# A change to a kernel

A Trainium2 kernel in raw Bass. Each change is traced through the code before it is run; then its result is given, and at the end why.

## The inputs

From the reference program:

~~~python
D_MODEL = 1024
BATCH = 1
SEQ = 256
DEPTH = 2
GRID_W = 64
HEAD_DIM = 128
ATTN_WIDTH = D_MODEL
N_HEADS = ATTN_WIDTH // HEAD_DIM
N_KV_HEADS = 2
GROUP = N_HEADS // N_KV_HEADS
KV_WIDTH = N_KV_HEADS * HEAD_DIM
Q_BLOCK = 128
ROPE_THETA = 10000.0
ROPE_HALF = HEAD_DIM // 2
POOL_WINDOWS = (2, 4, 8, 16)
N_POOL_GROUPS = 4
POOL_WIDTH = D_MODEL // 2
POOL_GROUP_DIM = POOL_WIDTH // N_POOL_GROUPS
IN_COLS = ATTN_WIDTH + 2 * KV_WIDTH + POOL_WIDTH + 2 * D_MODEL
N_PEER_HEADS = 8
PEER_QUERY_DIM = 512
SUBKEY_DIM = PEER_QUERY_DIM // 2
N_KEYS = 128
N_EXPERTS = N_KEYS * N_KEYS
PEER_TOPK = 16
TOKEN_BLOCK = 128
N_ADA = 6
EPS = 1e-6
DEPTH_2 = 4
N_MIXERS = 3
HEAD_DIM_2 = 64
ROT_DIM = HEAD_DIM_2 // 4
ROPE_THETA_2 = 500000.0
NORM_EPS = 1e-6
D_FF = 4 * D_MODEL
DIFF_HEADS = D_MODEL // (2 * HEAD_DIM_2)
DIFF_QK_WIDTH = DIFF_HEADS * 2 * HEAD_DIM_2
DIFF_V_DIM = 2 * HEAD_DIM_2
DIFF_IN = 2 * DIFF_QK_WIDTH + DIFF_HEADS * DIFF_V_DIM
DENSE_Q_BLOCK = 128
MOBA_TOPK = 3
def setup_inputs(seed=0):
    out = dict(first_inputs(seed))
    for name, value in second_inputs(seed + 1).items():
        if name != "x":
            out[name + "_2"] = value
    return out
def setup_inputs(seed=0):
    import zlib
    import numpy as np
    out = dict(_drawn_inputs(seed))
    spreads = {}
    factors = {'q_norm_w': 8.0,
     'k_norm_w': 8.0,
     'pool_scale': 2.972,
     'mlp_norm_g_2': 3.204,
     'diff_lam_q2_2': 4.059,
     'diff_subln_g_2': 3.852,
     'swa_b_in_2': 25.668,
     'swa_sinks_2': 18.377,
     'final_norm_g_2': 7.86}
    for name, (base, spread) in spreads.items():
        noise = np.random.default_rng([zlib.crc32(name.encode()), seed]).standard_normal(out[name].shape)
        drawn = base * np.exp(spread * noise) if base else spread * noise
        out[name] = __import__('jax').numpy.asarray(drawn.astype(out[name].dtype))
    for name, factor in factors.items():
        out[name] = (out[name] * factor).astype(out[name].dtype)
    return out
~~~

## The kernel

This version passes the check below. Parts that the changes do not touch are left out, as marked.

~~~python
from contextlib import ExitStack
import concourse.bass as bass
import numpy as np
from concourse import mybir
F32 = mybir.dt.float32
F32R = mybir.dt.float32r
I32 = mybir.dt.int32
U32 = mybir.dt.uint32
ALU = mybir.AluOpType
ACT = mybir.ActivationFunctionType
AX = mybir.AxisListType.X
P = 128
D = 1024
S = 256
NT = S // P
KC = D // P
UC = 512
RING = 4
RING2 = 2
NPC = 4
DEPTH = 2
# ... lines 22 to 42 left out
SWA_UNITS = [(D, 256), (0, UC), (UC, 256), (UC + 256, 256)]
# ... lines 44 to 47 left out
COFF = {}
# ... lines 49 to 53 left out
def const_table():
    t = np.zeros((P, CW), np.float32)
    def put(name, a):
        lo, hi = COFF[name]
# ... lines 58 to 71 left out
    for w in POOL_WINDOWS:
        lo = np.clip(tok - w // 2, 0, S)
        hi = np.clip(tok + w // 2, 0, S)
# ... lines 75 to 112 left out
class Counts:
    def __init__(self, ring=RING):
        self.ring = ring
# ... lines 116 to 125 left out
        self.slot = [0] * ring
    def next_slot(self):
        s = self.unit % self.ring
# ... lines 129 to 131 left out
FIRST_UNITS = ([(("ada", 4), 2), (("in", 1), 1), (("ada", 5), 3), (("in", 2), 0), (("ada", 6), 2),
                (("in", 3), 1), (("ada", 7), 3), (("in", 4), 0), (("in", 5), 1), (("ada", 8), 2), (("in", 6), 0),
                (("ada", 9), 3), (("in", 7), 1)])
LATER_UNITS = [(("o", 0), 0), (("o", 1), 1), (("w", 0), 2), (("w", 1), 3)]
NMIX = 4
DENSE_AT = {2: 1, 3: 2, 4: 3}
SOON_AT = {1: 1, 2: 2, 3: 3}
SWA_HIGH_AT = {13: 0, 15: 1, 16: 2, 17: 3}
# ... lines 140 to 147 stand in the diff
ASKED = {1: 2, 2: 3, 4: 4, 6: 5, 8: 6, 10: 7}
SUM_AT = {u: q for q, u in enumerate(SUMS)}
def unit_table():
    at, n = {}, [0] * RING
# ... lines 152 to 156 left out
FIRST_ADA = [("ada", n) for n in range(4, 10)]
INS1 = ["x", "c", "ada_w", "ada_b", "norm_mix_w", "w_in", "q_norm_w", "k_norm_w", "w_attn_o",
# ... lines 159 to 164 left out
def program(nc, T, out):
    with ExitStack() as ctx:
        def sb(name, shape, dt=F32):
            return ctx.enter_context(nc.sbuf_tensor(name, shape, dt))
        def sem(name):
            return ctx.enter_context(nc.semaphore(name))
        ctx.enter_context(nc.allow_non_contiguous_dma(reason="small parameter vectors"))
        const = sb("const", [P, CRES])
        def cst(name):
            lo, hi = COFF[name]
            return const[:, lo:hi]
# ... lines 176 to 179 left out
        xT = sb("xT", [P, KC, S])
# ... lines 181 to 183 left out
        proj = sb("proj", [P, NT, 4096])
        ring_at = nc.sbuf_base
        ring = sb("ring", [P, RING, KC, UC])
# ... lines 187 to 192 left out
        cact = sb("cact", [P, KC])
# ... lines 194 to 197 left out
        pr = sb("pr", [P, 2, NT, S])
# ... lines 199 to 222 left out
        psT = ctx.enter_context(nc.psum_tensor("psT", [P, 2, 512], F32))
        psS = ctx.enter_context(nc.psum_tensor("psS", [P, 2, 512], F32))
# ... lines 225 to 273 left out
        def query_weights(h):
            return ring[:, query_slot(h), :, :] if h else query0
        def idx_at(cb):
            return psS[:, 0, 32 * (cb % 2):32 * (cb % 2) + TOPK]
        def w_at(cb):
# ... lines 279 to 287 stand in the diff
        bias_row = vbuf[:, 0:2, :].rearrange("p a d -> p (a d)")
        def split_tensor(name, shape, at):
            return nc.alloc_sbuf_tensor_at(name, shape, F32R, offset=at)
# ... lines 291 to 295 left out
        def raw_unit(slot):
            if slot < 2:
                return ring[:, slot, :, :].rearrange("p k n -> p (k n)")
            return vbuf[:, 4 * slot - 8:4 * slot - 4, :].rearrange("p b d -> p (b d)")
        def xT_full(g):
            buf = (pr, pT)[g // 2][:, :, :, :].rearrange("p a b s -> p (a b) s")
# ... lines 302 to 306 left out
        def rl(b):
            return proj[:, 1, b * 1024:(b + 1) * 1024]
        def raw_piece(slot, p, kind, w):
            if kind == "block":
                return ring[:, slot, :, p * P:(p + 1) * P]
            return ring[:, slot, :, :].rearrange("p k n -> p (k n)")[:, p * w:(p + 1) * w]
# ... lines 313 to 315 left out
        s_const = sem("const_loaded")
        s_c = sem("c_loaded")
        s_wide = sem("wide_params_loaded")
# ... lines 319 to 329 stand in the diff
        q_ld = [sem(f"query_slot_loaded{i}") for i in range(2)]
        s_masks = sem("masks_loaded")
        s_par = sem("params_loaded")
        s_poolw = sem("pool_weights_loaded")
        ld = [sem(f"ring_slot_loaded{i}") for i in range(RING)]
        x_ready = sem("x_ready")
        n_sq = sem("norm_squares")
        n_rec = sem("norm_reciprocal")
        n_rstd = sem("norm_rstd")
# ... lines 339 to 346 left out
        s_ada = sem("ada_done")
        acc_ready = sem("ada_partial_sums_ready")
# ... lines 349 to 369 left out
        sk_ld = [sem(f"sub_keys_loaded{i}") for i in range(2)]
        sk_done = sem("sub_keys_transposed")
# ... lines 372 to 389 left out
        it_done = sem("indices_by_pair_done")
        it_used = sem("indices_by_pair_copied")
# ... lines 392 to 416 left out
        achain = sem("act_step")
        pchain = sem("pool_step")
        s_out = sem("output_stored")
# ... lines 420 to 426 stand in the diff
                   merged_ready, x0_ready, rec0_ready, rstd0_ready, ps0_done, ps0_used, sk_done, sk_used, q_done, q_used, ps_done, ps_used,
                   idx_ready, u_free, v_free, h_ready, xr_ready, gate_ready, gelu_ready,
                   s_m8, ri_ready, it_done, it_used, rw_ready, wt_done, wst_ready,
# ... lines 430 to 441 left out
        def _(sp):
            def unit(u, src, *free):
# ... lines 444 to 448 left out
                sp.dma_start((raw_unit(slot) if u[0] == "in" or u in FIRST_ADA else ring[:, slot, :, :].rearrange("p k n -> p (k n)"))
                             .rearrange("p (k n) -> p k n", k=KC), src).then_inc(ld[slot], 16)
            def cols_of(w, lo, n):
                return w.rearrange("(k p) n -> p k n", p=P)[:, :, lo:lo + n]
            sp.dma_start(cact[:, :], T["c"].rearrange("a (k p) -> p (a k)", p=P)).then_inc(s_c, 16)
            for n in range(NMIX):
                sp.dma_start(ring[:, n, :, :], cols_of(T["ada_w"][0], n * UC, UC)).then_inc(pre_ld[n], 16)
            sp.dma_start(x[:, :, :], T["x"][0].rearrange("(t p) d -> p t d", p=P)).then_inc(s_const, 16)
            sp.dma_start(const[:, :], T["consts"][:, 0:CRES]).then_inc(s_const, 16)
            sp.wait_ge(pre_acc, 1)
            def first_unit(w):
                for p in range(NPC):
                    sp.dma_start(ring[:, 0, 2 * p:2 * p + 2, :], cols_of(w, 0, UC)[:, 2 * p:2 * p + 2, :]).then_inc(in0_ld[p], 16)
# ... lines 462 to 468 left out
            for l in range(DEPTH):
                sp.dma_start(prow[0:48, :], T["ada_b"][l].rearrange("(r j) -> r j", j=P)).then_inc(s_par, 16)
                sp.dma_start(prow[48:56, :], T["norm_mix_w"][l].rearrange("(r j) -> r j", j=P)).then_inc(s_par, 16)
                sp.dma_start(prow[56:64, :], T["norm_ffn_w"][l].rearrange("(r j) -> r j", j=P)).then_inc(s_par, 16)
                sp.dma_start(prow[64:72, :], T["c"].rearrange("a (r j) -> (a r) j", j=P)).then_inc(s_par, 16)
                sp.dma_start(prow[72:76, :], T["pool_scale"][l].rearrange("(r j) -> r j", j=P)).then_inc(s_par, 16)
                def w_in(n, *free):
                    unit(("in", n), cols_of(T["w_in"][l], n * UC, UC), *free)
                def ada(n, *free):
# ... lines 478 to 485 left out
                sp.dma_start(wrow[:, 0, :], T["q_norm_w"][l].rearrange("(a d) -> a d", a=1).to_broadcast([P, HD1])).then_inc(s_wide, 16)
                sp.dma_start(wrow[:, 1, :], T["k_norm_w"][l].rearrange("(a d) -> a d", a=1).to_broadcast([P, HD1])).then_inc(s_wide, 16)
                sp.dma_start(mixw[:, :, :], T["pool_mix_w"][l].rearrange("g c d -> c g d")).then_inc(s_wide, 16)
# ... lines 489 to 492 left out
                for g in range(2):
                    lo = (3 * g + 2) * D
                    sp.dma_start(rowb[:, g, :], T["ada_b"][l][lo:lo + D].rearrange("(a d) -> a d", a=1).to_broadcast([P, D])).then_inc(s_wide, 16)
# ... lines 496 to 498 left out
                ada(7, *summed(5))
                w_in(4, *split(2))
                w_in(5, *split(3))
                ada(8, *summed(6))
                w_in(6, *split(4))
                ada(9, *summed(7))
                w_in(7, *split(5))
                unit(("o", 0), cols_of(T["w_attn_o"][l], 0, UC), *split(6))
                unit(("o", 1), cols_of(T["w_attn_o"][l], UC, UC), *split(7))
                sp.wait_ge(*summed(8))
                sp.dma_start(poolw, T["w_pool_o"][l].rearrange("(k p) n -> p k n", p=P)).then_inc(s_poolw, 16)
                unit(("w", 0), cols_of(T["w_out"][l], 0, UC), lin_done, 8)
                unit(("w", 1), cols_of(T["w_out"][l], UC, UC))
                def query_load(h):
# ... lines 513 to 547 stand in the diff
                    query_load(h)
                    if h > 3:
                        sp.wait_ge(sk_done, h - 1)
                    keys_load(h)
# ... lines 552 to 554 left out
                first_unit(T["w_in"][l + 1] if l + 1 < DEPTH else T["diff_w_in_2"][0])
                if l + 1 == DEPTH:
                    for name in ("causal", "band"):
                        sp.dma_start(cst(name), T["consts"][:, COFF[name][0]:COFF[name][1]]).then_inc(s_masks, 16)
# ... lines 559 to 568 left out
            for i, m in enumerate(MIXERS2):
# ... lines 570 to 578 left out
                def unit2(src, kc=KC, cols=UC):
# ... lines 580 to 583 left out
                    sp.dma_start(dst.rearrange("p (k n) -> p k n", k=kc), src).then_inc(ld[slot], 16)
                for n, (lo, cols) in enumerate(units):
# ... lines 586 to 589 left out
                    if i == 0 and n == 1:
                        sp.wait_ge(x_done, 2 * DEPTH + 2)
# ... lines 592 to 600 left out
                with sp.Fori(0, 3) as r:
                    for k, src in enumerate((down[2 * r], up[2 * r + 2], down[2 * r + 1], up[2 * r + 3])):
# ... lines 603 to 605 left out
                        sp.dma_start(dst.rearrange("p (k n) -> p k n", k=KC if k % 2 else 4), src).then_inc(ld[at], 16)
# ... lines 607 to 614 left out
        def _(pe):
# ... lines 616 to 622 left out
            def tr_all(C, buf):
                for k in range(0, KC, 2):
                    tr_group(C, [buf[:, t, (k + b) * P:(k + b + 1) * P] for b in range(2) for t in range(NT)])
# ... lines 626 to 661 left out
            def swa_columns(C, b):
                for n in range(4):
                    blk, t = b + n // 2, n % 2
                    src = xn[:, t, (blk - 8) * P:(blk - 7) * P] if b == 8 else proj[:, t, blk * P:(blk + 1) * P]
# ... lines 666 to 696 left out
            def attention(C, m, v_piece=None, late=None, v_at=DENSE_AT, early=None):
# ... lines 698 to 700 left out
                for i in range(m.nsub + 4):
# ... lines 702 to 705 left out
                    if i < m.nsub:
                        g = C.sc + i
                        qb, kb, lo, hi = m.score_operands(i)
# ... lines 709 to 735 left out
            def values(C, m, o):
# ... lines 737 to 742 left out
                for t in range(NT):
                    mine = [(n, kt) for n, (kt, tt) in enumerate(m.blocks()) if tt == t]
                    for n, kt in mine:
                        mm = pe.matmul(lin[:, g % 2, t * m.width:(t + 1) * m.width],
                                       probsT[:, n * P:(n + 1) * P], proj[:, kt, a:b],
# ... lines 748 to 755 stand in the diff
                mm.then_inc(pre_sum if first else mix_done, 1)
            def ada_sum(n):
                q = SUM_AT["ada", n]
                pe.wait_ge(acc_ready, q + 1)
                acc = ada_acc[:, q % 2, :]
                row = {4: psS[:, 1, :], 5: psT[:, 1, :], 10: psS[:, 1, :], 11: psS[:, 1, :]}
                if n in row:
                    mm = pe.matmul(row[n], ones, acc, start=True, stop=True)
                else:
                    for j in range(4):
                        mm = pe.matmul(psS[:, 0, 4 * n + j:4 * n + j + 1], acc[:, j * P:(j + 1) * P], ones[:, 0:1],
                                       start=True, stop=True)
                mm.then_inc(s_ada, 1)
# ... lines 769 to 772 left out
            for l in range(DEPTH):
                C = Counts()
                pe.wait_ge(s_par, 80)
# ... lines 776 to 785 left out
                for n in range(8):
                    first_linear(C, n, sums_in(n))
                    if n == 4:
                        pe.wait_ge(gate_read, 1)
                        pe.wait_ge(lin_used, 4)
                        for g in range(NPG):
                            for kt in range(NT):
                                lo = COFF["pool"][0] + (g * NT + kt) * S
# ... lines 794 to 797 left out
                    if n == 5:
                        pe.wait_ge(pl_cp, 1)
                        pe.wait_ge(s_wide, 80)
# ... lines 801 to 816 left out
                later = l + 1 < DEPTH
# ... lines 818 to 843 left out
                def out_columns(u):
                    slot, landed = UNIT_AT["w", u]
                    pe.wait_ge(ld[slot], landed)
                    return ring[:, slot, :, :]
                def early_keys(h):
                    pe.wait_ge(sk_ld[h], 16)
# ... lines 850 to 853 left out
                    mm.then_inc(sk_done, 1)
# ... lines 855 to 869 left out
                def query_keys(h):
                    pe.wait_ge(sk_ld[h % 2], 16 * (h // 2 + 1))
# ... lines 872 to 881 left out
                    mm.then_inc(sk_done, 1)
                    pe.wait_ge(q_ld[query_slot(h)], 16 * ((h - 1) // 2 + 1))
# ... lines 884 to 903 left out
                def indices_by_pair(c):
                    pe.wait_ge(ri_ready, c + 1)
                    if c == 1:
                        pe.wait_ge(it_used, 1)
                    pe.matmul(idx_at(c), rep_i[:, c % 2, :], cst("g16"), start=True, stop=True,
                              skip_group_check=True).then_inc(it_done, 1)
                def weights_by_pair(c):
                    pe.wait_ge(rw_ready, c + 1)
                    if c + 1 < NCH:
                        pe.wait_ge(it_used, c + 2)
                    pe.matmul(w_at(c), rep_w, cst("g16"), start=True, stop=True, skip_group_check=True).then_inc(wt_done, 1)
                def expert_sum(c):
                    t = CHUNKS[c][1]
                    last = c >= NCH - NT
                    pe.wait_ge(wst_ready, c + 1)
                    for s in range(NSET):
# ... lines 920 to 922 left out
                        for half in range(2):
                            for b in range(4):
                                mm = pe.matmul(lin[32 * b:32 * b + 32, 2 * half + t, :], wst[:, c % 2, 4 * b + s, :],
                                               vrow(SETROWS * s + b)[:, half * 512:(half + 1) * 512], start=False, stop=last and s == NSET - 1,
# ... lines 927 to 936 left out
                            if s == 1:
                                key_scores(ASKED[c])
                    if c == 0:
# ... lines 940 to 947 stand in the diff
                    pe.wait_ge(ld[slot], landed)
                for k in range(KC):
                    if k % 2 == 0:
# ... lines 951 to 955 left out
                    for u in range(2):
                        mm = pe.matmul(lin[:, u, :], xT[:, k, 0:P], ring[:, u, k, :], start=(k == 0), stop=(k == KC - 1))
# ... lines 958 to 971 left out
                def second_tile_attn(k0, k1):
                    for k in range(k0, k1):
                        mm = pe.matmul(lin[:, 2, :], xT[:, k, P:2 * P], ring[:, 0, k, :], start=(k == 0), stop=(k == KC - 1))
                    if k1 == KC:
                        C.lin += 1
                        mm.then_inc(lin_done, 1)
                pe.wait_ge(s_poolw, 16)
                half_linear(2, 0, mixT, 4, poolw[:, :, 0:UC])
                half_linear(3, 0, mixT, 4, poolw[:, :, UC:2 * UC], first_merged)
                pe.wait_ge(lin_used, lin0 + 2)
                half_linear(0, 0, xT, KC, out_columns(0), second_merged)
# ... lines 983 to 996 stand in the diff
                tile_query(0, 0)
                pe.wait_ge(lin_used, lin0 + 6)
                rows_back(0)
                tile_scores(0, 0)
                second_tile_attn(5, KC)
                pe.wait_ge(lin_used, lin0 + 4)
                half_linear(3, 1, mixT, 4, poolw[:, :, 0:UC])
# ... lines 1004 to 1011 stand in the diff
                pe.wait_ge(ps0_used, 1)
                early_keys(1)
                indices_by_pair(0)
                tr2 = C.tr
                pe.wait_ge(lin_used, lin0 + 10)
                for g in range(2):
                    merged_group(1, g, lin[:, g, :])
                pe.wait_ge(q_ld[0], 16)
# ... lines 1020 to 1025 stand in the diff
                half_linear(2, 1, xT, KC, out_columns(0), merged_copied)
                half_linear(3, 1, xT, KC, out_columns(1))
                pe.wait_ge(lin_done, lin0 + 12)
                pe.sem_inc(v_free, 2)
# ... lines 1030 to 1059 left out
            def row_groups(C, first, used=None):
                if used is None:
                    pe.wait_ge(x_ready, 1)
# ... lines 1063 to 1220 left out
        def _(act):
            chain = [0]
            def link(ins):
                chain[0] += 1
                ins.then_inc(achain, 1)
                act.wait_ge(achain, chain[0])
            def norm(C, layer=None):
                if C.x:
                    act.wait_ge(x_ready, C.x)
# ... lines 1230 to 1232 left out
                for t in range(NT):
                    if t:
                        act.wait_ge(n_sq, 2 * n + 1)
                    elif n:
                        act.wait_ge(n_rstd, n)
                    if layer is not None:
                        wait_loop(act, x_done, 2 * layer + (t + 1), alone=True)
                    act.activation(tokb[:, 0, :], x[:, t, :], ACT.Square, accum_out=st[:, t:t + 1]).then_inc(n_sq, 1)
                act.wait_ge(n_rec, n + 1)
                act.activation(st[:, 4:6], st[:, 2:4], ACT.Sqrt).then_inc(n_rstd, 1)
# ... lines 1243 to 1281 left out
            act.activation(cact[:, :], cact[:, :], ACT.Silu).then_inc(s_cact, 1)
            act.wait_ge(s_const, 32)
            for l in range(DEPTH):
# ... lines 1285 to 1287 left out
                def first_high(n, p):
# ... lines 1289 to 1291 left out
                    elif p == 0:
                        act.wait_ge(ld[slot], landed)
# ... lines 1294 to 1334 left out
                def norm_row(t, ready, rec, rstd):
                    act.wait_ge(*ready)
                    act.activation(tokb[:, t, :], x[:, t, :], ACT.Square, accum_out=st[:, t:t + 1]).then_inc(n_sq, 1)
                    act.wait_ge(*rec)
                    act.activation(st[:, 4 + t:5 + t], st[:, 2 + t:3 + t], ACT.Sqrt).then_inc(rstd, 1)
                def keys_copy(h):
                    act.wait_ge(sk_done, h + 1)
# ... lines 1342 to 1345 left out
                def query_copies(h):
                    keys_copy(h)
                    for half in range(2):
                        act.wait_ge(q_done, 2 * h + half + 1)
                        lo = 2 - 2 * half
                        act.activation(qTx[:, lo:lo + 2, :].rearrange("p a s -> p (a s)"), psS[:, 1, :], ACT.Copy).then_inc(q_used, 1)
# ... lines 1352 to 1397 left out
            def row_squares(C):
                act.wait_ge(x_ready, C.x)
                n = C.norm
                for t in range(NT):
                    if t:
                        act.wait_ge(n_sq, 2 * n + 1)
                    act.activation(tokb[:, 0, :], x[:, t, :], ACT.Square, accum_out=st[:, t:t + 1]).then_inc(n_sq, 1)
                C.norm += 1
            def row_rstd(C, i):
                act.wait_ge(n_rec, C.norm)
                act.activation(st[:, 4:6], st[:, 2:4], ACT.Sqrt).then_inc(n_rstd, 1)
                act.wait_ge(n_rstd, i + 2)
            def high_at(slot, landed, q0, kind, w, first=False, pieces=range(NPC)):
                first_of_all = isinstance(landed, int) and landed == 0
                if pieces[0] == 0 and not first_of_all:
                    wait_loop(act, ld[slot], landed)
                for p in pieces:
                    if first_of_all:
                        act.wait_ge(in0_ld[p], 16 * DEPTH + 16)
# ... lines 1417 to 1430 left out
            def xT_high(C, gains, k0=0, k1=KC, banks=None):
                for k in range(k0, k1, 2):
                    act.wait_ge(tr_done, C.tr + 1)
                    src = psT[:, C.tr % 2, :] if banks is None else banks[k // 2]
# ... lines 1435 to 1529 left out
            act.wait_ge(x_ready, C.x)
# ... lines 1531 to 1533 left out
        def _(dve):
            chain = [0]
            def link(ins):
                chain[0] += 1
                ins.then_inc(dchain, 1)
                dve.wait_ge(dchain, chain[0])
# ... lines 1540 to 1545 left out
            def norm(C, gain_row=None):
                n = C.norm
                dve.wait_ge(n_sq, 2 * n + 2)
                link(dve.tensor_scalar(st[:, 2:4], st[:, 0:2], 1.0 / D, EPS, ALU.mult, ALU.add))
                link(dve.reciprocal(st[:, 2:4], st[:, 2:4]))
                dve.sem_inc(n_rec, 1)
                dve.wait_ge(n_rstd, n + 1)
# ... lines 1553 to 1561 left out
            def row_stats(C):
                dve.wait_ge(n_sq, 2 * C.norm + 2)
                link(dve.tensor_scalar(st[:, 2:4], st[:, 0:2], 1.0 / D, EPS, ALU.mult, ALU.add))
                link(dve.reciprocal(st[:, 2:4], st[:, 2:4]))
                dve.sem_inc(n_rec, 1)
                C.norm += 1
            def tr_copy(C, dst, scale=None, shift=None, bank=None):
                dve.wait_ge(tr_done, C.tr + 1)
                for b in range(2):
                    src = (psT[:, C.tr % 2, :] if bank is None else bank)[:, b * S:(b + 1) * S]
                    if scale is None:
                        ins = dve.tensor_copy(dst(b), src)
                    elif shift is None:
                        ins = dve.tensor_scalar(dst(b), src, scale(b), None, ALU.mult)
                    else:
                        ins = dve.tensor_scalar(dst(b), src, scale(b), shift(b), ALU.mult, ALU.add)
                ins.then_inc(tr_used, 1)
                C.tr += 1
            def tr_all(C, scale=None, shift=None):
                for k in range(0, KC, 2):
                    tr_copy(C, lambda b: xT[:, k + b, :],
                            None if scale is None else (lambda b: scale[:, k + b:k + b + 1]),
                            None if shift is None else (lambda b: shift[:, k + b:k + b + 1]))
            def residual_unit(C, gates, n):
# ... lines 1586 to 1594 left out
                if n == 1:
                    dve.wait_ge(lin_used, C.lin)
                    dve.sem_inc(x_ready, 1)
# ... lines 1598 to 1607 left out
            def residual_half(C, n, ready, row_scale=None):
# ... lines 1609 to 1619 left out
                if n == 1:
                    dve.wait_ge(lin_used, C.lin)
                    dve.sem_inc(x_ready, 1)
# ... lines 1623 to 1633 left out
            def xT_low(C, gains, k0=0, k1=KC, banks=None):
                for k in range(k0, k1, 2):
                    C.xh += 1
                    dve.wait_ge(xh_ready, C.xh)
                    src = psT[:, C.tr % 2, :] if banks is None else banks[k // 2]
# ... lines 1639 to 1738 left out
            def partial_sums(acc, w, ready, half=None):
                if half != 1:
                    link(dve.tensor_scalar(acc, w[0], cact[:, 0:1], None, ALU.mult))
                for k in {None: range(1, KC), 0: range(1, KC // 2), 1: range(KC // 2, KC)}[half]:
                    ins = dve.scalar_tensor_tensor(out=acc, in0=w[k], scalar=cact[:, k:k + 1], in1=acc,
# ... lines 1744 to 1748 left out
            def ada_unit(n, half=None):
                q = SUM_AT["ada", n]
                slot, landed = UNIT_AT["ada", n]
                src = raw_unit(slot).rearrange("p (k n) -> p k n", k=KC)
                if half != 1:
                    dve.wait_ge(ld[slot], landed)
# ... lines 1755 to 1776 stand in the diff
                    dve.wait_ge(s_ada, SUM_AT["ada", 9] + 1)
                sums = psS[:, 0, lo:lo + 16] if a else mix_sums[:, :]
                link(dve.tensor_tensor(modc[:, lo:lo + 16], sums, pcol[:, lo:lo + 16], ALU.add))
                link(dve.tensor_scalar(aff[:, a, :], modc[:, lo + 8:lo + 16], 1.0, None, ALU.add))
                link(dve.tensor_tensor(aff[:, a, :], aff[:, a, :], pcol[:, w:w + 8], ALU.mult))
            def gate_row(a, half, src):
                dve.wait_ge(s_ada, SUM_AT["ada", 6 * a + 4 + half] + 1)
                row = rowb[:, a, half * UC:(half + 1) * UC]
                link(dve.tensor_tensor(row, row, src, ALU.add))
# ... lines 1786 to 1796 left out
            dve.wait_ge(pre_sum, NMIX)
            link(dve.tensor_copy(mix_sums[:, :], psS[:, 0, 256:256 + 4 * NMIX]))
            for l in range(DEPTH):
# ... lines 1800 to 1832 left out
                dve.wait_ge(s_wide, 80)
# ... lines 1834 to 1876 left out
                mod_columns(1, 56)
                for b in (2, 4, 6):
                    gqa_columns(C, GQA, b)
# ... lines 1880 to 1889 stand in the diff
                    dve.tensor_tensor(tokb[:, t, cols], lin[:, bank, :], proj[:, t, 2048 + u * UC:2048 + (u + 1) * UC], ALU.mult).then_inc(lin_used, 1)
                    C.lin += 1
                def pool_gated(t, u, bank):
                    dve.wait_ge(lin_done, C.lin + 1)
                    gate = proj[:, t, 3072 + u * UC:3072 + (u + 1) * UC]
                    dve.tensor_tensor(gate, lin[:, bank, :], gate, ALU.mult).then_inc(lin_used, 1)
                    C.lin += 1
                def merged(t, u):
                    dve.wait_ge(lin_used, C.lin)
                    cols = slice(u * UC, (u + 1) * UC)
                    dve.tensor_tensor(tokb[:, t, cols], tokb[:, t, cols], proj[:, t, 3072 + u * UC:3072 + (u + 1) * UC], ALU.add).then_inc(merged_ready, 1)
                def residual_row(t, u):
# ... lines 1902 to 1906 left out
                    if u == 1:
                        dve.wait_ge(lin_used, C.lin)
                        dve.sem_inc(x_ready if t else x0_ready, 1)
                def norm_row(t):
                    dve.wait_ge(n_sq, 2 + t + 1)
                    link(dve.tensor_scalar(st[:, 2 + t:3 + t], st[:, t:t + 1], 1.0 / D, EPS, ALU.mult, ALU.add))
                    link(dve.reciprocal(st[:, 2 + t:3 + t], st[:, 2 + t:3 + t]))
                    dve.sem_inc(n_rec if t else rec0_ready, 1)
                    dve.wait_ge(*((n_rstd, 2) if t else (rstd0_ready, 1)))
# ... lines 1916 to 1921 left out
                def scaled_columns(t, bank):
                    for g in range(2):
                        dve.wait_ge(tr_done, C.tr + 1)
                        for n in range(4):
                            k = 4 * g + n
                            ins = dve.tensor_scalar(xT[:, k, t * P:(t + 1) * P], bank(g)[:, n * P:(n + 1) * P], aff[:, 1, k:k + 1],
# ... lines 1928 to 1933 left out
                        dve.tensor_copy(tokb[:, t, g * UC:(g + 1) * UC], lin[:, g, :]).then_inc(tr_used, 1)
                        C.tr += 1
                psT_bank = lambda g: psT[:, g, :]
# ... lines 1937 to 1951 stand in the diff
                norm_row(0)
# ... lines 1953 to 1958 stand in the diff
                def top16(src, work, n, v, iu):
                    link(dve.max(v[:, 0:8], src))
                    link(dve.max_index(iu[:, 0:8], v[:, 0:8], src))
                    link(dve.match_replace(work, v[:, 0:8], src, -3e38))
# ... lines 1963 to 2013 left out
                def take_indices(c):
                    dve.wait_ge(it_done, c + 1)
                    dve.tensor_copy(eidxT[:, c % 4, :], idx_at(c)).then_inc(it_used, 1)
# ... lines 2017 to 2041 left out
                def stationaries(c):
# ... lines 2043 to 2046 left out
                    dve.tensor_tensor(wst[:, c % 2, :, :].rearrange("p (b s) n -> p b s n", b=4),
                                      cst("m32").rearrange("p (a s n) -> p a s n", a=1, s=4).to_broadcast(grid),
                                      w_at(c).rearrange("p (b s n) -> p b s n", b=4, s=4).to_broadcast(grid),
                                      ALU.mult).then_inc(wst_ready, 1)
# ... lines 2051 to 2056 stand in the diff
                pool_gated(1, 1, 0)
                gated(1, 1, 1)
                merged(1, 1)
                dve.wait_ge(merged_ready, 4)
# ... lines 2061 to 2072 left out
                if later:
                    dve.wait_ge(mix_done, NMIX)
# ... lines 2075 to 2142 left out
            dve.sem_inc(x_ready, 1)
# ... lines 2144 to 2146 left out
            dve.wait_ge(rope_cs, DEPTH)
            dve.wait_ge(s_masks, 32)
            for i, m in enumerate(MIXERS2):
# ... lines 2150 to 2167 left out
                if m is SWA:
                    dve.wait_ge(s_late, 32)
                    dve.wait_ge(n_rstd, i + 2)
                    def projected(n, done):
                        lo, w = SWA_UNITS[n]
# ... lines 2173 to 2305 left out
            dve.wait_ge(n_rstd, DEPTH2 + 2)
# ... lines 2307 to 2311 left out
        def _(pool):
            table = {"u": T["expert_u"].rearrange("l e d -> (l e) d"), "v": T["expert_v"].rearrange("l e d -> (l e) d")}
            for l in range(DEPTH):
                for n in range(8):
                    slot = UNIT_AT["in", n][0] if n else 0
# ... lines 2317 to 2343 stand in the diff
                        pool.wait_ge(idx_ready, c + 1)
                    if n >= GB:
                        pool.wait_ge(h_ready, n - GB + 4)
# ... lines 2347 to 2353 left out
                def v_rows(q):
                    c, s = q // NSET, q % NSET
                    if s == 0:
                        pool.wait_ge(it_used, c + 1)
# ... lines 2358 to 2400 left out
~~~

## The check

Each version is built for the chip and then run in the instruction-level simulator with its race detector on. The run must end, and the outputs must be finite and agree with the reference within bounds. A version can fail by a data race, a semaphore race, a deadlock, NaN or inf, wrong values, a read of memory that it has not written, or a refusal by the build. The simulator fills memory that was never written with NaN and refuses most reads of bytes that still belong to an earlier tile.

## Change 1, to the kernel above

~~~diff
--- before.py
+++ after.py
@@ -140,8 +140,10 @@
 SPREAD_AT = {3: 1, 6: 2, 9: 3}
 O_HIGH_AT = {5: 0, 7: 1, 9: 2, 12: 3}
 SUMS = [("ada", n) for n in range(4, 12)]
-QUARTERS = 8
-SLABS = NMIX * KC
+QUARTERS = 4 * (2 + NMIX)
+LATE_BUF = [j % 4 if j < 20 else (1, 3)[j % 2] for j in range(QUARTERS)]
+LATE_BEFORE = [max([i for i in range(j) if LATE_BUF[i] == LATE_BUF[j]], default=None) for j in range(QUARTERS)]
+LATE_LANDED = [16 * LATE_BUF[:j + 1].count(LATE_BUF[j]) for j in range(QUARTERS)]
 CHUNKS = [(0, 0), (1, 0), (0, 1), (1, 1)] + [(h, t) for h in range(2, PH) for t in range(NT)]
 NCH = len(CHUNKS)
 ROWS_TAKEN = [1 + sum(CHUNKS[i][1] != CHUNKS[i - 1][1] for i in range(1, c + 1)) for c in range(NCH)]
@@ -279,9 +281,8 @@
             return psS[:, 0, 32 * (cb % 2) + 16:32 * (cb % 2) + 32]
         mixw = sm[:, 0, :, :].rearrange("p t s -> p (t s)").rearrange("p (g n) -> p g n", g=NPG)
         ones = prow[:, :]
-        late_at = [proj[:, t, 2 * UC:4 * UC].rearrange("p (k n) -> p k n", n=UC) for t in range(2)]
-        slab_at = [proj[:, i % 2, (i // 2) * UC:(i // 2 + 1) * UC] for i in range(4)]
-        mix_acc = [cst("causal"), cst("band")]
+        late_at = [proj[:, b % 2, (b // 2) * 2 * UC:(b // 2 + 1) * 2 * UC].rearrange("p (k n) -> p k n", n=UC) for b in range(4)]
+        mix_acc = [cst("causal"), cst("band"), ring[:, 2, 0, :], ring[:, 2, 1, :]]
         mix_sums = modc[:, 0:4 * NMIX]
         ada_acc = rope_t[:, :, :].rearrange("p (a b) n -> p a (b n)", a=2)
         sc2 = xn[:, :, :].rearrange("p t (b n) -> p (t b) n", n=256)
@@ -319,11 +320,9 @@
         pre_ld = [sem(f"first_mix_unit_loaded{i}") for i in range(NMIX)]
         pre_acc = sem("first_mix_partial_sums_ready")
         pre_sum = sem("first_mix_sums_done")
-        late_ld = [sem(f"late_unit_quarter_loaded{i}") for i in range(2)]
+        late_ld = [sem(f"late_unit_quarter_loaded{i}") for i in range(4)]
         late_read = sem("late_unit_quarter_read")
-        slab_ld = [sem(f"next_mix_slab_loaded{i}") for i in range(4)]
-        mix_scaled = sem("next_mix_slab_scaled")
-        mix_step = sem("next_mix_slab_added")
+        mix_acc_ready = sem("next_mix_partial_sums_ready")
         mix_done = sem("next_mix_sum_done")
         gates_read = sem("second_gate_rows_read")
         q0_ld = sem("first_query_weights_loaded")
@@ -420,7 +419,7 @@
         arrive = sem("layer_arrived")
         go = sem("layer_go")
         waits_met = sem("waits_met")
-        cleared = [ld, sk_ld, late_ld, slab_ld, q_ld, [late_read, mix_scaled, mix_step, mix_done, gates_read, q0_ld, s_par, s_wide, s_poolw, x_ready, n_sq, n_rec, n_rstd,
+        cleared = [ld, sk_ld, late_ld, q_ld, [late_read, mix_acc_ready, mix_done, gates_read, q0_ld, s_par, s_wide, s_poolw, x_ready, n_sq, n_rec, n_rstd,
                    xn_ready, tr_done, tr_used, lin_done, lin_used, p_tr, p_col, s_ada,
                    acc_ready, qk_ready, hn_sq, hn_rs, sc_done, sc_used, sm_max,
                    ex_done, pn_done, pt_copied, pt_done, pv_done, pv_used, pl_mm, pl_cp, tok_ready,
@@ -513,35 +512,33 @@
                     sp.dma_start(query_weights(h), cols_of(T["w_query"][l], h * UC, UC)).then_inc(q_ld[query_slot(h)] if h else q0_ld, 16)
                 def keys_load(h):
                     sp.dma_start((pr if h < 2 else skn)[:, h % 2, :, :], T["sub_keys"][l][h].rearrange("q n d -> n q d")).then_inc(sk_ld[h % 2], 16)
-                def late_quarter(j):
-                    if j >= 2:
-                        sp.wait_ge(late_read, j - 1)
-                    k = 2 * (j % 4)
-                    sp.dma_start(late_at[j % 2], cols_of(T["ada_w"][l], (10 + j // 4) * UC, UC)[:, k:k + 2, :]).then_inc(late_ld[j % 2], 16)
-                def slabs(lo, hi):
-                    for i in range(lo, hi) if l + 1 < DEPTH else []:
-                        if i >= 4:
-                            sp.wait_ge(mix_step, i - 3)
-                        sp.dma_start(slab_at[i % 4], cols_of(T["ada_w"][l + 1], (i // KC) * UC, UC)[:, i % KC, :]).then_inc(slab_ld[i % 4], 16)
+                def late_quarters(lo, hi):
+                    for j in range(lo, hi if l + 1 < DEPTH else min(hi, 8)):
+                        if LATE_BEFORE[j] is not None:
+                            sp.wait_ge(late_read, LATE_BEFORE[j] + 1)
+                        n, k = j // 4, 2 * (j % 4)
+                        src = cols_of(T["ada_w"][l], (10 + n) * UC, UC) if n < 2 else cols_of(T["ada_w"][l + 1], (n - 2) * UC, UC)
+                        sp.dma_start(late_at[LATE_BUF[j]], src[:, k:k + 2, :]).then_inc(late_ld[LATE_BUF[j]], 16)
                 sp.wait_ge(tr_used, 4 + 5)
-                slabs(0, 14)
+                late_quarters(0, 2)
                 sp.wait_ge(pv_done, GQA.nout)
-                late_quarter(0)
-                late_quarter(1)
+                late_quarters(2, 4)
                 keys_load(0)
+                late_quarters(4, 8)
                 query_load(0)
                 keys_load(1)
-                for j in range(2, QUARTERS):
-                    late_quarter(j)
-                    slabs(10 + 2 * j, 12 + 2 * j)
-                slabs(26, SLABS)
+                late_quarters(8, 18)
                 sp.wait_ge(s_ada, SUM_AT["ada", 11] + 1)
                 sp.dma_start(m8[:, :], T["consts"][:, CRES:CW]).then_inc(s_m8, 16)
+                late_quarters(18, 23)
                 sp.wait_ge(lin_done, 8 + 7)
                 query_load(1)
+                late_quarters(23, 24)
                 sp.wait_ge(lin_done, 8 + 10)
                 query_load(2)
                 sp.wait_ge(lin_done, 8 + 11)
+                if l + 1 < DEPTH:
+                    sp.wait_ge(mix_done, NMIX)
                 keys_load(2)
                 for h in range(3, PH):
                     sp.wait_ge(q_done, 2 * h - 2)
@@ -748,8 +745,8 @@
                                        start=(kt == 0), stop=(kt == mine[-1][1]))
                 mm.then_inc(pv_done, 1)
             def mix_sum(n, first=False):
-                acc = ada_acc[:, n % 2, :] if first else mix_acc[n % 2]
-                pe.wait_ge(*((pre_acc, n + 1) if first else (mix_step, KC * (n + 1))))
+                acc = ada_acc[:, n % 2, :] if first else mix_acc[n]
+                pe.wait_ge(pre_acc if first else mix_acc_ready, n + 1)
                 for j in range(4):
                     mm = pe.matmul(psS[:, 0, 256 + 4 * n + j:256 + 4 * n + j + 1], acc[:, j * P:(j + 1) * P],
                                    one_col if first else cst("iota")[:, 1:2], start=True, stop=True, skip_group_check=True)
@@ -940,8 +937,6 @@
                         indices_by_pair(2)
                 token_group(0)
                 token_group(1)
-                if later:
-                    mix_sum(0)
                 pe.wait_ge(pv_used, C.out)
                 for u in range(2):
                     slot, landed = UNIT_AT["o", u]
@@ -983,14 +978,12 @@
                 half_linear(1, 0, xT, KC, out_columns(1))
                 pe.wait_ge(sk_used, 1)
                 ada_sum(10)
-                if later:
-                    mix_sum(1)
                 pe.wait_ge(lin_used, lin0 + 3)
-                second_tile_attn(0, 1 if later else 2)
+                second_tile_attn(0, 2)
                 pe.wait_ge(gates_read, 1)
                 ada_sum(11)
                 normed_rows(0, lambda g: psT[:, g, :])
-                second_tile_attn(1 if later else 2, 5)
+                second_tile_attn(2, 5)
                 pe.wait_ge(q0_ld, 16)
                 pe.wait_ge(gates_read, 2)
                 pe.wait_ge(tr_used, C.tr)
@@ -1004,8 +997,8 @@
                 pe.wait_ge(tr_used, C.tr)
                 half_linear(0, 1, mixT, 4, poolw[:, :, UC:2 * UC])
                 if later:
-                    mix_sum(2)
-                    mix_sum(3)
+                    mix_sum(0)
+                    mix_sum(1)
                 half_linear(1, 1, xT, KC, ring[:, 1, :, :])
                 pe.wait_ge(lin_done, lin0 + 9)
                 pe.sem_inc(v_free, 1)
@@ -1020,6 +1013,9 @@
                 pe.wait_ge(sk_used, 2)
                 tile_query(1, 0)
                 tile_scores(1, 0)
+                if later:
+                    mix_sum(2)
+                    mix_sum(3)
                 def merged_copied(k):
                     if k % 4 == 0:
                         pe.wait_ge(tr_used, tr2 + k // 4 + 1)
@@ -1755,22 +1751,24 @@
                     if q >= 2:
                         dve.wait_ge(s_ada, q - 1)
                 partial_sums(ada_acc[:, q % 2, :], [src[:, k, :] for k in range(KC)], acc_ready, half)
-            def late_quarter(j):
-                q = SUM_AT["ada", 10 + j // 4]
-                acc = ada_acc[:, q % 2, :]
-                dve.wait_ge(late_ld[j % 2], 16 * (j // 2 + 1))
-                if j % 4 == 0:
-                    dve.wait_ge(s_ada, q - 1)
-                for b in range(2):
-                    k, w = 2 * (j % 4) + b, late_at[j % 2][:, b, :]
-                    if k == 0:
-                        ins = dve.tensor_scalar(acc, w, cact[:, 0:1], None, ALU.mult)
-                    else:
-                        ins = dve.scalar_tensor_tensor(out=acc, in0=w, scalar=cact[:, k:k + 1], in1=acc, op0=ALU.mult, op1=ALU.add)
-                    link(ins)
-                dve.sem_inc(late_read, 1)
-                if j % 4 == 3:
-                    dve.sem_inc(acc_ready, 1)
+            def late_quarters(lo, hi, last):
+                for j in range(lo, min(hi, last)):
+                    n = j // 4
+                    q = SUM_AT["ada", 10 + n] if n < 2 else None
+                    acc = mix_acc[n - 2] if q is None else ada_acc[:, q % 2, :]
+                    dve.wait_ge(late_ld[LATE_BUF[j]], LATE_LANDED[j])
+                    if j % 4 == 0 and q is not None:
+                        dve.wait_ge(s_ada, q - 1)
+                    for b in range(2):
+                        k, w = 2 * (j % 4) + b, late_at[LATE_BUF[j]][:, b, :]
+                        if k == 0:
+                            ins = dve.tensor_scalar(acc, w, cact[:, 0:1], None, ALU.mult)
+                        else:
+                            ins = dve.scalar_tensor_tensor(out=acc, in0=w, scalar=cact[:, k:k + 1], in1=acc, op0=ALU.mult, op1=ALU.add)
+                        link(ins)
+                    dve.sem_inc(late_read, 1)
+                    if j % 4 == 3:
+                        dve.sem_inc(acc_ready if n < 2 else mix_acc_ready, 1)
             def mod_columns(a, w):
                 lo = 24 * a
                 if a:
@@ -1880,10 +1878,17 @@
                 dve.wait_ge(lin_used, C.lin)
                 attention(C, GQA)
                 dve.wait_ge(pv_used, C.out)
-                tr_all(C)
                 later = l + 1 < DEPTH
-                for j in range(6):
-                    late_quarter(j)
+                late = QUARTERS if later else 8
+                def out_columns(k):
+                    tr_copy(C, lambda b: xT[:, k + b, :])
+                out_columns(0)
+                out_columns(2)
+                late_quarters(0, 1, late)
+                out_columns(4)
+                late_quarters(1, 2, late)
+                out_columns(6)
+                late_quarters(2, 6, late)
                 def gated(t, u, bank):
                     dve.wait_ge(lin_done, C.lin + 1)
                     cols = slice(u * UC, (u + 1) * UC)
@@ -1937,15 +1942,16 @@
                 lin_bank = lambda g: lin[:, g, :]
                 gated(0, 0, 0)
                 gated(0, 1, 1)
-                late_quarter(6)
-                late_quarter(7)
+                late_quarters(6, 8, late)
                 pool_gated(0, 0, 2)
                 merged(0, 0)
                 row_columns(0, 0, psT_bank)
                 pool_gated(0, 1, 3)
                 merged(0, 1)
                 row_columns(0, 1, psT_bank)
+                late_quarters(8, 11, late)
                 residual_row(0, 0)
+                late_quarters(11, 14, late)
                 residual_row(0, 1)
                 gate_row(1, 0, psS[:, 1, :])
                 dve.sem_inc(gates_read, 1)
@@ -1953,6 +1959,7 @@
                 gate_row(1, 1, psS[:, 1, :])
                 dve.sem_inc(gates_read, 1)
                 scaled_columns(0, psT_bank)
+                late_quarters(14, 20, late)
                 rows_back(0)
                 dve.wait_ge(merged_ready, 2)
                 dve.sem_inc(u_free, 4)
@@ -2051,6 +2058,7 @@
                 dve.wait_ge(s_m8, 16)
                 for step in range(4):
                     topk_part(0, step)
+                late_quarters(20, 24, late)
                 gated(1, 0, 2)
                 pool_gated(1, 0, 3)
                 merged(1, 0)
@@ -2317,27 +2325,6 @@
                     pool.wait_ge(hi_ready, NPC * n + NPC)
                     pool.tensor_tensor(part(3, 1, "flat", D), raw_unit(slot)[:, 3 * D:4 * D], part(3, 0, "flat", D).bitcast(F32),
                                        ALU.subtract).then_inc(lo3_ready, 1)
-                def slab_added(i):
-                    n = i // KC
-                    pool.wait_ge(mix_scaled, i - n)
-                    pool.wait_ge(mix_step, i)
-                    pool.tensor_tensor(mix_acc[n % 2], slab_at[i % 4], mix_acc[n % 2], ALU.add).then_inc(mix_step, 1)
-                for i in range(SLABS) if l + 1 < DEPTH else []:
-                    n, k = i // KC, i % KC
-                    if k == 0:
-                        if n >= 1:
-                            slab_added(i - 1)
-                        if n >= 2:
-                            pool.wait_ge(mix_done, n - 1)
-                        pool.wait_ge(slab_ld[i % 4], 16 * (i // 4 + 1))
-                        pool.tensor_scalar(mix_acc[n % 2], slab_at[i % 4], cact[:, 0:1], None, ALU.mult).then_inc(mix_step, 1)
-                    else:
-                        pool.wait_ge(slab_ld[i % 4], 16 * (i // 4 + 1))
-                        pool.tensor_scalar(slab_at[i % 4], slab_at[i % 4], cact[:, k:k + 1], None, ALU.mult).then_inc(mix_scaled, 1)
-                        if k > 1:
-                            slab_added(i - 1)
-                if l + 1 < DEPTH:
-                    slab_added(SLABS - 1)
                 def u_rows(c, g):
                     n = 16 * c + 4 * g
                     if g == 0:
~~~

### Trace

1. The diff in order.
 - Constants: QUARTERS becomes 24; LATE_BUF, LATE_BEFORE and LATE_LANDED are new; SLABS goes.
 - Views: late_at gets four buffers in proj; mix_acc gets four entries, the new two being `ring[:, 2, 0, :]` and `ring[:, 2, 1, :]`.
 - Semaphores: late_ld grows to four, slab_ld, mix_scaled and mix_step go, mix_acc_ready arrives; the cleared list follows.
 - SP queue: slabs and late_quarter become late_quarters, and keys_load(2) gains a wait on mix_done.
 - PE: mix_sum uses mix_acc[n] and mix_acc_ready; the calls move to after `half_linear(0, 1, ...)` and after tile_scores(1, 0); second_tile_attn is cut differently.
 - DVE: late_quarters(lo, hi, last), with new call sites.
 - Pool: the slab loop goes.

2. Tables. For j < 20 the buffer is j % 4. For j = 20, 21, 22, 23 it is 1, 3, 1, 3. LATE_BEFORE[20] = 17, [21] = 19, [22] = 20, [23] = 21. Buffer 1 is loaded by j = 1, 5, 9, 13, 17, 20, 22, so LATE_LANDED[20] = 96 and [22] = 112. DVE reads in order of j with `dve.sem_inc(late_read, 1)`, so the wait `LATE_BEFORE[j] + 1` means that the previous reader of that buffer has finished. Each buffer has its own semaphore, and a reload is issued only after the previous load was read, so two loads never share a count in flight. This closes.

3. Do the proj buffers overlap live data? Buffers 0 and 1 are columns 0:1024 of the two token tiles, the range that slab_at had, under the same `sp.wait_ge(tr_used, 4 + 5)`. Buffers 2 and 3 are columns 1024:2048, loaded after `pv_done` reaches GQA.nout, when the values have been read. The gates at 2048:4096 are not touched. On DVE, `u_free` rises by 4 after j = 14 to 19 are read, and j = 20 to 23 use tile 1 only. The placement of the gathered rows is left out; tile 0 is at least no longer used after that increment.

4. Does SP wait in a circle?
 - late_quarters(8, 18) ends with j = 17, needing late_read 14; DVE gets that from late_quarters(11, 14), before gates_read. PE's ada_sum(11) needs gates_read 1 and acc_ready from j = 7. So s_ada reaches the value SP wants before m8 is loaded.
 - j = 18 needs late_read 15 and j = 19 needs 16, both given within DVE's (14, 20). j = 21 needs 20. j = 22 needs 21, given when DVE reads j = 20 after topk_part(0), whose `s_m8` load SP has issued already.
 - j = 23 follows `lin_done` 15, the end of second_tile_attn, which PE reaches without j = 23.
 - mix_sum(0) and (1) need j = 11 and 15; mix_sum(2) and (3) need 19 and 23. None of these needs a later PE step among the printed lines. No cycle appears.

5. The removed Pool block carried the waits on mix_done for reuse of two accumulators. With four accumulators each is filled at most once per layer, so those waits have no successor to protect. DVE's two-operand form with a scalar column of cact is the form late_quarter used already, in SBUF; link() waits on each accumulation step before the next. The Trainium skill's Vector engine page warns that program order alone does not make a same-engine read-after-write safe; link() supplies the wait here.

6. Who owns ring[:, 2] while it accumulates? `LATER_UNITS = [(("o", 0), 0), (("o", 1), 1), (("w", 0), 2), (("w", 1), 3)]` puts w_out columns 0:512 in slot 2. SP loads them with `unit(("w", 0), cols_of(T["w_out"][l], 0, UC), lin_done, 8)`, before any late quarter. PE's out_columns(0) returns `ring[:, slot, :, :]` with slot 2. The first use is `half_linear(0, 0, xT, KC, out_columns(0), second_merged)`.

7. Is that the last use? No: `half_linear(2, 1, xT, KC, out_columns(0), merged_copied)` applies the same slot to the second token tile. Counting lin_done after lin0 = 8: o units 1, 2; pool halves 3, 4; w halves for tile 0 are 5, 6; second_tile_attn 7; half_linear(3, 1) 8; half_linear(0, 1) 9; half_linear(1, 1) 10; half_linear(2, 1) 11; half_linear(3, 1) 12. SP's `sp.wait_ge(lin_done, 8 + 11)` before keys_load(2) agrees with slot 2 being live up to number 11.

8. When does DVE write there? j = 16 has n = 4, so acc = mix_acc[2] = ring[:, 2, 0, :]; k = 0 makes it a `tensor_scalar` overwrite of 512 floats per partition. It runs in `late_quarters(14, 20, late)`, after scaled_columns(0). j = 20 has n = 5, acc = mix_acc[3] = ring[:, 2, 1, :], overwritten in `late_quarters(20, 24, late)`. Both precede gated(1, 0, 2), pool_gated(1, 0, 3), merged(1, 0) and merged(1, 1) on DVE.

9. Could half_linear(2, 1) run before these writes? Its stationary input is xT for tile 1, made from merged rows of tile 1; merged_group(1, g) precedes it, and merged_copied waits on tr_used from copies of those. DVE makes them after j = 23. PE also runs mix_sum(3), which waits for mix_acc_ready 4, immediately before it. So the read comes after the overwrite, by semaphores, on every schedule. Nothing reloads w_out in between: the next ring writes by SP are query_load(1), query_load(2) and keys_load(2), the last after number 11.

10. Is it a race instead? The earlier reader, half_linear(0, 0), has finished: scaled_columns(0) works on tile 0's normed rows, which follow the residual from that product through semaphores. The load by SP has landed before PE's first use. The overwrite is ordered before mix_sum(2) and (3) and before half_linear(2, 1). Every pair is ordered, so a detector has nothing to report here.

11. Effect. In layer 0, tile 1, columns 0:512 of the output projection contract k = 0 and 1 with partial ada sums in place of w_out rows 0:256. A quarter of the contraction is wrong for half the residual's columns, in 128 tokens. The numbers are finite. Layer 1 does not write these accumulators but takes the wrong x.

12. Other places, briefly. mix_sum writes columns 256 to 271 of bank 0 of psS, beside idx_at and w_at in columns 0 to 63; the DVE reads around tile_scores(1, 0) are partly left out, so a bank conflict there cannot be settled. The skill's PSUM page makes the bank × quadrant the unit of such a conflict; this remains only a possibility.

13. Weighing. The overwrite of live w_out rows is certain on every schedule and fully ordered, so it should appear as finite wrong outputs. A bank conflict is a lesser possibility, and a hang has no support in the printed lines. The forecast is wrong values.

Verdict before the run: it gives wrong values (chance of passing: 5 in 100).

### Result

The version failed with a data race.

~~~text
PsumBankConflict: PSUM bank conflict (core 0): PE WRITE(psS) and the earlier DVE READ(psS) both use PSUM bank 6, partitions 0-31, and nothing orders them: the earlier instruction is DVE instruction #355 and engine PE is only synchronized with DVE instructions through #354.
Prior Instruction I-13233 : DVE TensorCopy wait:S[indices_by_pair_done]>=1 out=[dt.uint32@pT_set+896:[[1024, 128], [1, 16]]] in=[dt.float32@psS_set:[[1024, 128], [1, 16]]]  update:S[indices_by_pair_copied]++1
Current Instruction I-1727 :  PE Matmult wait:S[next_mix_partial_sums_ready]>=3 out=[dt.float32@psS_set+264:[[1024, 128], [1, 1]]] in=[dt.float32@const_set+3977:[[4136, 128], [1, 1]], dt.float32@ring_set+8192:[[16384, 128], [1, 128]]] start_tensor_calc=True stop_tensor_calc=True tile_size=(128, 128) tile_position=(0, 0) 
~~~

## Trying a fix

The DVE copy waits for indices_by_pair_done 1: it is take_indices(0), reading idx_at(0) in psS bank 6. The PE write at psS+264, 256 + 4 * 2, waits for mix_acc_ready 3: it is mix_sum(2). Moving that call behind indices_by_pair(0) put it after a read that PE never awaits; step 12 left this open. mix_sum(2) and (3) need it_used 1, which the reported copy raises. Steps 6 to 9 hold too: ring_set+8192 is slot 2, still w_out for half_linear(2, 1), so mix_acc[2] and [3] must leave it. Reusing the two mask accumulators needs mix_done 1 before j = 16 and 2 before j = 20. mix_sum(0) therefore moves behind ada_sum(10), where the earlier kernel wrote this bank; mix_sum(1) can stay.

~~~diff
--- before.py
+++ after.py
@@ -283,5 +283,5 @@
         ones = prow[:, :]
         late_at = [proj[:, b % 2, (b // 2) * 2 * UC:(b // 2 + 1) * 2 * UC].rearrange("p (k n) -> p k n", n=UC) for b in range(4)]
-        mix_acc = [cst("causal"), cst("band"), ring[:, 2, 0, :], ring[:, 2, 1, :]]
+        mix_acc = [cst("causal"), cst("band")]
         mix_sums = modc[:, 0:4 * NMIX]
         ada_acc = rope_t[:, :, :].rearrange("p (a b) n -> p a (b n)", a=2)
@@ -746,5 +746,5 @@
                 mm.then_inc(pv_done, 1)
             def mix_sum(n, first=False):
-                acc = ada_acc[:, n % 2, :] if first else mix_acc[n]
+                acc = ada_acc[:, n % 2, :] if first else mix_acc[n % 2]
                 pe.wait_ge(pre_acc if first else mix_acc_ready, n + 1)
                 for j in range(4):
@@ -979,4 +979,6 @@
                 pe.wait_ge(sk_used, 1)
                 ada_sum(10)
+                if later:
+                    mix_sum(0)
                 pe.wait_ge(lin_used, lin0 + 3)
                 second_tile_attn(0, 2)
@@ -998,5 +1000,4 @@
                 half_linear(0, 1, mixT, 4, poolw[:, :, UC:2 * UC])
                 if later:
-                    mix_sum(0)
                     mix_sum(1)
                 half_linear(1, 1, xT, KC, ring[:, 1, :, :])
@@ -1015,4 +1016,5 @@
                 tile_scores(1, 0)
                 if later:
+                    pe.wait_ge(it_used, 1)
                     mix_sum(2)
                     mix_sum(3)
@@ -1756,8 +1758,10 @@
                     n = j // 4
                     q = SUM_AT["ada", 10 + n] if n < 2 else None
-                    acc = mix_acc[n - 2] if q is None else ada_acc[:, q % 2, :]
+                    acc = mix_acc[n % 2] if q is None else ada_acc[:, q % 2, :]
                     dve.wait_ge(late_ld[LATE_BUF[j]], LATE_LANDED[j])
                     if j % 4 == 0 and q is not None:
                         dve.wait_ge(s_ada, q - 1)
+                    if j % 4 == 0 and n >= 4:
+                        dve.wait_ge(mix_done, n - 3)
                     for b in range(2):
                         k, w = 2 * (j % 4) + b, late_at[LATE_BUF[j]][:, b, :]
~~~

The it_used wait orders the reported read before both sums, and slot 2 keeps w_out. mix_sum(0) needs j = 11, which DVE reads before gate_row(1, 0); j = 16 follows gate_row(1, 1), whose ada_sum(11) comes after mix_sum(0). mix_sum(1) needs only j = 15, so no cycle shows. Left-out readers of bank 6 around tile_scores(1, 0), or gathers into proj, could still hide a second fault; passing is more likely than not. Chance of passing: 71 in 100.

The patched version failed with a data race.

~~~text
RaceCondition: Single-core race (core 0)
WRITE(const) without proper synchronization with prior op WRITE(const) which is DVE instruction #344, but this WRITE is only synchronized with DVE instructions through #309.
Prior Instruction I-13205 : DVE TensorScalarPtr wait:S[dve_step]>=149 out=[dt.float32@const_set+1408:[[4136, 128], [1, 512]]] in=[dt.float32@proj_set+5632:[[8192, 128], [1, 512]], dt.float32@cact_set+3:[[8, 128], [1, 1]], dt.float32@const_set+1408:[[4136, 128], [1, 512]]] op0=AluOpType.mult reverse0=False op1=AluOpType.add reverse1=False apply_transpose=False is_tensor_scalar_addr=False is_scalar_tensor_tensor=True is_tensor_tensor_scan=False negate_second_output=False  update:S[dve_step]++1
[cut]
~~~

### A second try, on top of the first

The reported bank conflict is gone. The new message names DVE #344: cact_set+3 and proj_set+5632 (tile 1, buffer 3, second half) make it j = 21, filling mix_acc[1] after topk_part(0). The later writer of const is cut; it is ordered only after DVE #309. So the first patch fell short: the mask columns likely have another user once PE passes v_free 1. The kernel before the change read its last sum just before half_linear(1, 1, ...). A repair must end all four sums there. DVE thus reads j = 14 to 23 before rows_back(0), SP loads j = 23 without lin_done 15, mix_sum(1) moves before tile_query(0, 0) so that j = 20 gets mix_done 2, and mix_sum(2) and (3) return. They then precede indices_by_pair(0), so the it_used wait must go.

~~~diff
--- before.py
+++ after.py
@@ -531,8 +531,7 @@
                 sp.wait_ge(s_ada, SUM_AT["ada", 11] + 1)
                 sp.dma_start(m8[:, :], T["consts"][:, CRES:CW]).then_inc(s_m8, 16)
-                late_quarters(18, 23)
+                late_quarters(18, 24)
                 sp.wait_ge(lin_done, 8 + 7)
                 query_load(1)
-                late_quarters(23, 24)
                 sp.wait_ge(lin_done, 8 + 10)
                 query_load(2)
@@ -990,4 +989,6 @@
                 pe.wait_ge(gates_read, 2)
                 pe.wait_ge(tr_used, C.tr)
+                if later:
+                    mix_sum(1)
                 tile_query(0, 0)
                 pe.wait_ge(lin_used, lin0 + 6)
@@ -1000,5 +1001,6 @@
                 half_linear(0, 1, mixT, 4, poolw[:, :, UC:2 * UC])
                 if later:
-                    mix_sum(1)
+                    mix_sum(2)
+                    mix_sum(3)
                 half_linear(1, 1, xT, KC, ring[:, 1, :, :])
                 pe.wait_ge(lin_done, lin0 + 9)
@@ -1015,8 +1017,4 @@
                 tile_query(1, 0)
                 tile_scores(1, 0)
-                if later:
-                    pe.wait_ge(it_used, 1)
-                    mix_sum(2)
-                    mix_sum(3)
                 def merged_copied(k):
                     if k % 4 == 0:
@@ -1964,5 +1962,5 @@
                 dve.sem_inc(gates_read, 1)
                 scaled_columns(0, psT_bank)
-                late_quarters(14, 20, late)
+                late_quarters(14, 24, late)
                 rows_back(0)
                 dve.wait_ge(merged_ready, 2)
@@ -2063,5 +2061,4 @@
                 for step in range(4):
                     topk_part(0, step)
-                late_quarters(20, 24, late)
                 gated(1, 0, 2)
                 pool_gated(1, 0, 3)
~~~

The mask columns are now written before rows_back(0), whose tr_used PE awaits before half_linear(0, 1, ...), and last read where the earlier kernel read them. j = 20 needs mix_sum(1), which needs only j = 15 and scaled_columns(0); j = 23 needs late_read 22. No cycle shows in the printed lines. The risk is the unseen writer, if it is ordered by something earlier than assumed, or a hidden reader of bank 6. Chance of passing: 74 in 100.

The patched version passed the check.

The pass shows that the check found no fault in its run; the patched version was not run on a chip. It cures the fault, but gives up four separate accumulators and the quarters after topk_part(0). "The reported bank conflict is gone" outran its run, which may have stopped earlier. "A repair must end all four sums there" generalizes a report on one accumulator; the later user was guessed. The first try's "a read that PE never awaits" holds at mix_sum(2) and mix_sum(3) but not later on: indices_by_pair(1) waits for it_used 1. The mix_done wait before keys_load(2) stays but looks redundant: the four sums stand ahead of number 11 on PE, and SP already waits for number 11. No run of the patched version without that wait is shown.

## Why change 1 failed

The rule is in the message and in the Trainium skill's PSUM page: a TensorE write at the same time as a VectorE read of one bank and quadrant, columns disjoint or not, raises `PSUM_COLLISION`, and the read may return wrong data. Before the change all four sums stood ahead of `indices_by_pair(0)` on PE, and the copy waits for `it_done`, so the read came after them. The change put `mix_sum(2)` and `mix_sum(3)` behind it, and by the message PE is synchronized with DVE only through #354, the instruction before the copy. On a chip the fault would show only when the two overlap; no such run is shown.

The first try made a fault of its own: two writes to the same bytes need an order. In change 1 the quarters after `topk_part(0)` filled `ring[:, 2, 1, :]`; the first try sent them to an accumulator in `const`, and the other write did not wait for that fill. That other write is not printed, so which wait now covers the fill is not shown; only the pass says that it is ordered. In the kernel before the change the last sum was read before `half_linear(1, 1, ...)`; the patched version has that order again.

The trace in hindsight. Step 12 went wrong. It named "columns 256 to 271 of bank 0 of psS, beside idx_at" and then left the conflict as "only a possibility". The printed `dve.tensor_copy(eidxT[:, c % 4, :], idx_at(c)).then_inc(it_used, 1)`, PE's `indices_by_pair(0)` ahead of the calls, and `mix_sum`'s single wait on `mix_acc_ready` show a read whose only printed completion signal PE does not wait for at that place in the printed lines. The bodies of `tile_query` and `tile_scores` are left out; the message settles that no wait in them covers the read. Step 4 asked only whether the moved calls could hang. Step 10's "Every pair is ordered" looked at the ring alone, yet step 13 ranked by it, and its forecast of finite wrong outputs was false: the run ended at the conflict.

Steps 6 to 9 hold on the printed lines: slot 2 carries w_out until number 11, and j = 16 and j = 20 overwrite it. The patched version moves both accumulators off the ring, which fits, but no run shows those wrong values: the conflict stopped the run first.

Step 5 holds for the removed Pool waits, which guarded reuse of two accumulators. The patched version reuses two again and so puts waits on `mix_done` into DVE's queue.

To carry over. When a matmul is moved past another engine's read or write of the same PSUM bank and quadrant, check that one of the two waits, directly or through other semaphores, for the other to complete. Either direction will do; disjoint columns do not help.
